# Rebalancing the second LayerNorm's final scale, gain and bias steps across the Vector, Scalar and Pool engines, with a reordered schedule of the deferred steps

A Trainium2 kernel in Tile, reviewed for correctness before it was run.

## The reference

~~~python
import math
import jax, jax.numpy as jnp
from jax import lax
import numpy as np
D_MODEL = 1024
BATCH = 1
SEQ = 1024
DEPTH = 1
HEAD_DIM = 64
RET_HEADS = 8
ATTN_HEADS = 8
ATTN_KV_HEADS = 2
ATTN_GROUP = ATTN_HEADS // ATTN_KV_HEADS
RET_WIDTH = RET_HEADS * HEAD_DIM
ATTN_WIDTH = ATTN_HEADS * HEAD_DIM
KV_WIDTH = ATTN_KV_HEADS * HEAD_DIM
MIX_WIDTH = RET_WIDTH + ATTN_WIDTH
IN_PROJ_WIDTH = 4 * RET_WIDTH + ATTN_WIDTH + 2 * KV_WIDTH
CHUNK = 128
WINDOW = 128
BLOCK = 128
PLE_DIM = 256
FFN_HIDDEN = ((8 * D_MODEL + 767) // 768) * 256
ALPHA = (2.0 * DEPTH) ** 0.25
BETA = (8.0 * DEPTH) ** -0.25
LN_EPS = 1e-5
GN_EPS = 1e-5
NEG_INF = -1e30
kernel_name = "hybrid_retention_swa_deepnorm_encoder"
def _layer_norm(x, gain, bias):
    xf = x.astype(jnp.float32)
    mu = jnp.mean(xf, axis=-1, keepdims=True)
    var = jnp.mean(jnp.square(xf - mu), axis=-1, keepdims=True)
    return (xf - mu) * lax.rsqrt(var + LN_EPS) * gain.astype(jnp.float32) + bias.astype(jnp.float32)
def _retention_one_direction(q, k, v, log_gamma):
    b, h, s, d = q.shape
    n = s // CHUNK
    q = q.reshape(b, h, n, CHUNK, d)
    k = k.reshape(b, h, n, CHUNK, d)
    v = v.reshape(b, h, n, CHUNK, d)
    idx = jnp.arange(CHUNK, dtype=jnp.float32)
    diff = idx[:, None] - idx[None, :]
    lg = log_gamma[:, None, None]
    decay_in = jnp.where(diff >= 0, jnp.exp(lg * jnp.maximum(diff, 0.0)), 0.0)
    k_decay = jnp.exp(log_gamma[:, None] * (CHUNK - 1.0 - idx)[None, :])
    q_decay = jnp.exp(log_gamma[:, None] * (idx + 1.0)[None, :])
    chunk_decay = jnp.exp(log_gamma * CHUNK)
    scores = jnp.einsum('bhncd,bhnsd->bhncs', q, k) * decay_in[None, :, None]
    y_inner = jnp.einsum('bhncs,bhnse->bhnce', scores, v)
    kv = jnp.einsum('bhnsd,bhnse->bhnde', k * k_decay[None, :, None, :, None], v)
    def step(state, kv_n):
        return state * chunk_decay[None, :, None, None] + kv_n, state
    _, r_prev = lax.scan(step, jnp.zeros((b, h, d, d), q.dtype), jnp.moveaxis(kv, 2, 0))
    r_prev = jnp.moveaxis(r_prev, 0, 2)
    y_cross = jnp.einsum('bhncd,bhnde->bhnce', q * q_decay[None, :, None, :, None], r_prev)
    return (y_inner + y_cross).reshape(b, h, s, d)
def _bidirectional_retention(q, k, v, log_gamma_fwd, log_gamma_bwd, gn_gain, gate):
    b, s, _ = q.shape
    to_heads = lambda t: jnp.transpose(t.astype(jnp.float32).reshape(b, s, RET_HEADS, HEAD_DIM), (0, 2, 1, 3))
    qh, kh, vh = to_heads(q), to_heads(k) * (HEAD_DIM ** -0.5), to_heads(v)
    y_f = _retention_one_direction(qh, kh, vh, log_gamma_fwd)
    flip = lambda t: jnp.flip(t, axis=2)
    y_b = flip(_retention_one_direction(flip(qh), flip(kh), flip(vh), log_gamma_bwd))
    y = y_f + y_b
    mu = jnp.mean(y, axis=-1, keepdims=True)
    var = jnp.mean(jnp.square(y - mu), axis=-1, keepdims=True)
    y = (y - mu) * lax.rsqrt(var + GN_EPS)
    y = jnp.transpose(y, (0, 2, 1, 3)).reshape(b, s, RET_WIDTH) * gn_gain.astype(jnp.float32)
    return y * jax.nn.silu(gate.astype(jnp.float32))
def _alibi_slopes(n_heads):
    return 2.0 ** (-8.0 * (jnp.arange(n_heads, dtype=jnp.float32) + 1.0) / n_heads)
def _windowed_gqa(q, k, v, sink):
    b, s, _ = q.shape
    n = s // BLOCK
    qb = q.astype(jnp.float32).reshape(b, n, BLOCK, ATTN_KV_HEADS, ATTN_GROUP, HEAD_DIM)
    def neighbour_blocks(t):
        tp = jnp.pad(t.astype(jnp.float32).reshape(b, s, ATTN_KV_HEADS, HEAD_DIM),
                     ((0, 0), (BLOCK, BLOCK), (0, 0), (0, 0)))
        tp = tp.reshape(b, n + 2, BLOCK, ATTN_KV_HEADS, HEAD_DIM)
        return jnp.concatenate([tp[:, :-2], tp[:, 1:-1], tp[:, 2:]], axis=2)
    kb, vb = neighbour_blocks(k), neighbour_blocks(v)
    scores = jnp.einsum('bnqhgd,bnshd->bnhgqs', qb, kb) * (HEAD_DIM ** -0.5)
    qi = jnp.arange(BLOCK)
    kj = jnp.arange(3 * BLOCK)
    dist = jnp.abs(kj[None, :] - BLOCK - qi[:, None])
    key_pos = jnp.arange(n)[:, None] * BLOCK - BLOCK + kj[None, :]
    valid = (dist <= WINDOW)[None] & ((key_pos >= 0) & (key_pos < s))[:, None, :]
    slopes = _alibi_slopes(ATTN_HEADS).reshape(ATTN_KV_HEADS, ATTN_GROUP)
    alibi = -slopes[:, :, None, None] * dist.astype(jnp.float32)[None, None]
    scores = jnp.where(valid[None, :, None, None], scores + alibi[None, None], NEG_INF)
    sink_l = sink.astype(jnp.float32).reshape(ATTN_KV_HEADS, ATTN_GROUP)[None, None, :, :, None, None]
    m = jnp.maximum(jnp.max(scores, axis=-1, keepdims=True), sink_l)
    e = jnp.exp(scores - m)
    denom = jnp.sum(e, axis=-1, keepdims=True) + jnp.exp(sink_l - m)
    probs = e / denom
    out = jnp.einsum('bnhgqs,bnshd->bnqhgd', probs, vb)
    return out.reshape(b, s, ATTN_WIDTH)
def setup_inputs(seed: int = 0) -> dict:
    key = jax.random.key(seed)
    ks = jax.random.split(key, 18)
    nrm = lambda k, shape, scale: jax.random.normal(k, shape, jnp.float32) * scale
    base_log2 = -5.0 - jnp.arange(RET_HEADS, dtype=jnp.float32)
    return {
        "x": nrm(ks[0], (BATCH, SEQ, D_MODEL), 1.0),
        "p": nrm(ks[1], (DEPTH, BATCH, SEQ, PLE_DIM), 1.0),
        "w_in": nrm(ks[2], (DEPTH, D_MODEL, IN_PROJ_WIDTH), D_MODEL ** -0.5),
        "ret_decay_fwd": base_log2[None] + nrm(ks[3], (DEPTH, RET_HEADS), 0.1),
        "ret_decay_bwd": base_log2[None] + nrm(ks[4], (DEPTH, RET_HEADS), 0.1),
        "ret_gn_gain": 1.0 + nrm(ks[5], (DEPTH, RET_WIDTH), 0.02),
        "attn_sink": nrm(ks[6], (DEPTH, ATTN_HEADS), 0.5),
        "w_out": nrm(ks[7], (DEPTH, MIX_WIDTH, D_MODEL), BETA * MIX_WIDTH ** -0.5),
        "ln1_gain": 1.0 + nrm(ks[8], (DEPTH, D_MODEL), 0.02),
        "ln1_bias": nrm(ks[9], (DEPTH, D_MODEL), 0.02),
        "w_ffn_gate": nrm(ks[10], (DEPTH, D_MODEL, FFN_HIDDEN), D_MODEL ** -0.5),
        "w_ffn_up": nrm(ks[11], (DEPTH, D_MODEL, FFN_HIDDEN), D_MODEL ** -0.5),
        "w_ffn_down": nrm(ks[12], (DEPTH, FFN_HIDDEN, D_MODEL), BETA * FFN_HIDDEN ** -0.5),
        "w_ple_proj": nrm(ks[13], (DEPTH, PLE_DIM, D_MODEL), BETA * PLE_DIM ** -0.5),
        "w_ple_gate": nrm(ks[14], (DEPTH, D_MODEL, D_MODEL), D_MODEL ** -0.5),
        "ln2_gain": 1.0 + nrm(ks[15], (DEPTH, D_MODEL), 0.02),
        "ln2_bias": nrm(ks[16], (DEPTH, D_MODEL), 0.02),
    }
def reference(x, p, w_in, ret_decay_fwd, ret_decay_bwd, ret_gn_gain, attn_sink, w_out,
              ln1_gain, ln1_bias, w_ffn_gate, w_ffn_up, w_ffn_down, w_ple_proj, w_ple_gate,
              ln2_gain, ln2_bias):
    split_points = [RET_WIDTH, 2 * RET_WIDTH, 3 * RET_WIDTH, 4 * RET_WIDTH,
                    4 * RET_WIDTH + ATTN_WIDTH, 4 * RET_WIDTH + ATTN_WIDTH + KV_WIDTH]
    h = x.astype(jnp.float32)
    for i in range(DEPTH):
        u = jnp.einsum('bsd,de->bse', h, w_in[i].astype(jnp.float32))
        rq, rk, rv, rg, aq, ak, av = jnp.split(u, split_points, axis=-1)
        lg_f = jnp.log1p(-jnp.exp2(ret_decay_fwd[i].astype(jnp.float32)))
        lg_b = jnp.log1p(-jnp.exp2(ret_decay_bwd[i].astype(jnp.float32)))
        y_ret = _bidirectional_retention(rq, rk, rv, lg_f, lg_b, ret_gn_gain[i], rg)
        y_att = _windowed_gqa(aq, ak, av, attn_sink[i])
        mix = jnp.einsum('bse,ed->bsd', jnp.concatenate([y_ret, y_att], axis=-1),
                         w_out[i].astype(jnp.float32))
        h = _layer_norm(ALPHA * h + mix, ln1_gain[i], ln1_bias[i])
        g = jnp.einsum('bsd,df->bsf', h, w_ffn_gate[i].astype(jnp.float32))
        up = jnp.einsum('bsd,df->bsf', h, w_ffn_up[i].astype(jnp.float32))
        ffn = jnp.einsum('bsf,fd->bsd', jax.nn.silu(g) * up, w_ffn_down[i].astype(jnp.float32))
        ple = jnp.einsum('bsr,rd->bsd', p[i].astype(jnp.float32), w_ple_proj[i].astype(jnp.float32))
        ple_gate = jax.nn.sigmoid(jnp.einsum('bsd,de->bse', h, w_ple_gate[i].astype(jnp.float32)))
        h = _layer_norm(ALPHA * h + ffn + ple_gate * ple, ln2_gain[i], ln2_bias[i])
    return h.astype(x.dtype)
_drawn_inputs = setup_inputs
def setup_inputs(seed=0):
    import zlib
    import numpy as np
    out = dict(_drawn_inputs(seed))
    spreads = {}
    factors = {'ret_gn_gain': 8.0,
     'attn_sink': 8.0,
     'ln1_gain': 2.96,
     'ln1_bias': 2.809,
     'ln2_gain': 2.864,
     'ln2_bias': 2.858}
    for name, (base, spread) in spreads.items():
        noise = np.random.default_rng([zlib.crc32(name.encode()), seed]).standard_normal(out[name].shape)
        drawn = base * np.exp(spread * noise) if base else spread * noise
        out[name] = __import__('jax').numpy.asarray(drawn.astype(out[name].dtype))
    for name, factor in factors.items():
        out[name] = (out[name] * factor).astype(out[name].dtype)
    return out
~~~

## The kernel before

This version passed the check below.

Parts that the change does not touch are left out, as marked.

~~~python
import concourse.bass as bass
import concourse.tile as tile
from concourse import mybir
F32 = mybir.dt.float32
F32R = mybir.dt.float32r
AF = mybir.ActivationFunctionType
ALU = mybir.AluOpType
AX = mybir.AxisListType
PSUM = bass.MemoryType.PSUM
P = 128
S = 1024
D = 1024
KT = D // P
NT = S // P
HF = 512
NPAIR = 4
HID = 2816
NHID = HID // P
ALPHA = 2.0 ** 0.25
EPS = 1e-5
NKT = 3 * P
WARM = 7
NSC = 4
C_ID, C_DP, C_DN = 0, 128, 256
C_QF, C_QB, C_BASE = 384, 512, 640
C_KF, C_KB, C_MH, C_TWO, C_BD = 1024, 1025, 1026, 1027, 1028
C_W = 1030
C_MF, C_MB = 1030, 1158
def layer(tc, xT, xn, w_first, w_mt, w_rv, w_out, w_pg, w_pe, pT, w_gu, w_dn,
          consts, dec_b, dec_c, sink, gng, lnp, out):
    nc = tc.nc
    act, dve, pool, pe, sp = nc.scalar, nc.vector, nc.gpsimd, nc.tensor, nc.sync
    import contextlib
    es = contextlib.ExitStack()
    ent = es.enter_context
    cp = ent(tc.tile_pool(name="cp", bufs=1))
    ps = ent(tc.tile_pool(name="ps", bufs=2, space=PSUM))
    cstack = ent(contextlib.ExitStack())
    big = cstack.enter_context(tc.tile_pool(name="big", bufs=1))
    wp = cstack.enter_context(tc.tile_pool(name="wp", bufs=4))
# ... lines 41 to 44 left out
    def bank(tag, shape=(P, HF)):
        return ps.tile(list(shape), F32, tag=tag, bufs=NB[tag], name=nm("b" + tag))
    NB = {"mm": 2, "s": 2, "t": 2, "o": 2}
# ... lines 48 to 52 left out
    def split(raw, hi, lo):
        act.activation(hi, raw, AF.Copy)
        dve.tensor_tensor(lo, raw, hi.bitcast(F32), ALU.subtract)
    def mm3(o, lh, ll, rh, rl, start, stop):
# ... lines 57 to 60 left out
    def cmm(key, *args, **kw):
        ins = pe.matmul(*args, **kw)
        if key in last:
            tc.add_manual_dep(ins.ins, last[key], mybir.DependencyInfo(
                mybir.DependencyClass.NoSync, mybir.DependencyReason.DATA), reason="accumulation order")
        last[key] = ins.ins.name
    def rawt(w):
        return wp.tile([P, w], F32, tag="raw", bufs=2, name=nm("raw"))
    def unit(src, pl=None, tag="w", cut=1):
        r = rawt(HF)
        sp.dma_start(r, src)
        t = (pl or wp).tile([P, 2, HF], F32R, tag=tag, bufs=4, name=nm("w"))
        split(r, t[:, 0, :], t[:, 1, :])
        return t
    def unit2(src, pl=None, tag="w"):
# ... lines 76 to 78 left out
        for i in range(2):
            t = (pl or wp).tile([P, 2, HF], F32R, tag=tag, bufs=4, name=nm("w"))
# ... lines 81 to 83 left out
    def big16(shape=(P, 2, 2, S)):
        return big.tile(list(shape), F32R, tag="H", bufs=4, name=nm("H"))
    bp = cstack.enter_context(contextlib.ExitStack())
    bpool = bp.enter_context(tc.tile_pool(name="bp", bufs=1))
    def bt(shape, tag, bufs=None, dt=F32):
        return bpool.tile(list(shape), dt, tag=tag, bufs=bufs, name=nm(tag))
    zero = bt([P, HF], "sq", 1, mybir.dt.bfloat16)
    pool.memset(zero, 0.0)
    zb = bank("o")
    for _ in range(WARM):
# ... lines 94 to 101 left out
    with tc.manual_schedule(engines={mybir.EngineType.DVE, mybir.EngineType.SP}):
        for kt in range(KT):
# ... lines 104 to 107 left out
            if kt == 0:
# ... lines 109 to 114 left out
                def first_w(j):
                    wt_ = wp.tile([P, 2, HF], F32R, tag="w", bufs=4, name=nm("w"))
# ... lines 117 to 120 left out
                wf = [first_w(0)]
            else:
                if kt % 2 == 0:
                    wf = unit2(w_first[kt // 2])
# ... lines 125 to 131 left out
            xs.append(xt)
            for m, h in ([(m, h) for m in range(4) for h in range(2)] if kt else [(m, h) for h in range(2) for m in range(4)]):
                sl = slice(h * HF, (h + 1) * HF)
                mm3(st[m, h], w[:, 0, m * P:(m + 1) * P], w[:, 1, m * P:(m + 1) * P],
                    xt[:, 0, sl], xt[:, 1, sl], kt == 0, kt == KT - 1)
    cst = cp.tile([P, C_W], F32, name="cst")
    sp.dma_start(cst, consts[:, 0:C_W])
    masks = cp.tile([P, 2, P], mybir.dt.bfloat16, name="masks")
    mraw = bt([P, 2, P], "sq", 1)
    sp.dma_start(mraw, consts[:, C_MF:C_MF + 2 * P].rearrange("p (a b) -> p a b", a=2))
    pool.tensor_copy(masks, mraw)
    ident = cst[:, C_ID:C_ID + P]
    skb = cp.tile([P, 8], F32, name="skb")
    sp.dma_start(skb, sink.partition_broadcast(P))
    gn = cp.tile([P, 4], F32, name="gn")
    sp.dma_start(gn, gng)
    rr = cp.tile([P, 24], F32, name="rr")
# ... lines 149 to 151 left out
    lt = cp.tile([P, 4, 24], F32, name="lt")
    t_, u_, d_, m_ = (lt[:, i, :] for i in range(4))
    pool.tensor_tensor(t_, cst[:, C_TWO:C_TWO + 1].to_broadcast([P, 24]), rr, ALU.pow)
    dve.tensor_scalar(u_, t_, -1.0, 1.0, ALU.mult, ALU.add)
    act.activation(rr, u_, AF.Ln)
    dve.tensor_scalar(d_, u_, 1.0, None, ALU.subtract)
# ... lines 158 to 160 left out
    dve.reciprocal(m_, d_)
    dve.tensor_tensor(rr, rr, m_, ALU.mult)
    lg = cp.tile([P, 24], F32, name="lg")
    dve.scalar_tensor_tensor(lg, rr, -1.0, t_, ALU.mult, ALU.mult)
    kd = cp.tile([P, 2, 8], F32, name="kd")
    act.activation(kd[:, 0, :], lg[:, 0:8], AF.Exp, scale=cst[:, C_KF:C_KF + 1])
    act.activation(kd[:, 1, :], lg[:, 8:16], AF.Exp, scale=cst[:, C_KB:C_KB + 1])
    cd = cp.tile([P, 8], F32, name="cd")
    act.activation(cd, lg[:, 16:24], AF.Exp, scale=float(P))
    def slope(i, g):
        return 2.0 ** -(i + 4 * g + 1)
    def ev_rk(b, rk, h):
        act.activation(rk[:, h * HF:(h + 1) * HF], b, AF.Copy, scale=0.125)
    def ev_rq(b, rq, h):
        dve.tensor_copy(rq[:, h * HF:(h + 1) * HF], b)
    def ev_aq(b, qs, h, i):
        sl = slice(h * HF, (h + 1) * HF)
        for g in range(2):
            sc_ = 0.125 / slope(i, g)
            a = slice(64 * g, 64 * g + 64)
            z = slice(64 * (1 - g), 64 * (1 - g) + 64)
            act.activation(qs[g][a, sl], b[a], AF.Copy, scale=sc_)
            dve.scalar_tensor_tensor(qs[g][z, sl], b[a], sc_, qs[g][a, sl].bitcast(F32), ALU.mult, ALU.subtract)
    def new_pair():
        return (bt([P, S], "rkq", 3), bt([P, S], "rkq", 3),
# ... lines 186 to 189 left out
    for g in range(2):
        pool.memset(kz[g][64 * (1 - g):64 * (1 - g) + 64, :].bitcast(F32), 0.0)
    for h in range(2):
        ev_aq(st[0, h], pairs[0][2], h, 0)
    for h in range(2):
        sl = slice(h * HF, (h + 1) * HF)
        b = st[1, h]
        for g in range(2):
            a = slice(64 * g, 64 * g + 64)
            z = slice(64 * (1 - g), 64 * (1 - g) + 64)
            act.activation(k1[g][a, sl], b[a], AF.Copy)
            dve.tensor_tensor(kz[g][a, sl], b[a], k1[g][a, sl].bitcast(F32), ALU.subtract)
            act.activation(k1[g][z, sl], b[a], AF.Copy)
    for h in range(2):
        ev_rk(st[2, h], pairs[0][0], h)
# ... lines 205 to 240 left out
    def av_turn(h):
        tb = bank("t", (P, 4, P))
        for j in range(4):
            pe.transpose(tb[:, j, :], avt[h][:, j * P:(j + 1) * P], ident)
        act.activation(av[:, 4 * h:4 * h + 4, :], tb, AF.Copy)
    rv = bt([P, NT, HF], "rv")
    def proj_rv():
        wr = []
        def load(kt):
            r = rawt(HF)
            sp.dma_start(r, w_rv[kt])
            t = big.tile([P, 2, HF], F32R, tag="A", bufs=8, name=nm("A")) if kt < 6 else \
# ... lines 253 to 256 left out
        def step(t, kt):
# ... lines 258 to 262 left out
            if kt == KT - 1:
                if t % 2:
                    dve.tensor_copy(rv[:, t, :], b)
                else:
                    act.activation(rv[:, t, :], b, AF.Copy)
        return [lambda kt=kt: load(kt) for kt in range(KT)], \
            [lambda t=t, kt=kt: step(t, kt) for t in range(NT) for kt in range(KT)]
    class Retention:
        def __init__(self, i, y):
# ... lines 272 to 276 left out
            for d, c in ((0, C_QF), (1, C_QB)):
                act.activation(self.qd[:, d, :], cst[:, c:c + P], AF.Exp, scale=lg[:, 16 + 4 * d + i:17 + 4 * d + i])
            self.dt = bt([P, 2, P], "dt")
            for h in range(2):
                e = bt([P, 2, P], "sq", 1)
                act.activation(e[:, 0, :], cst[:, C_DP:C_DP + P], AF.Exp, scale=lg[:, 2 * i + h:2 * i + h + 1])
                act.activation(e[:, 1, :], cst[:, C_DN:C_DN + P], AF.Exp, scale=lg[:, 8 + 2 * i + h:9 + 2 * i + h])
                pool.tensor_tensor(e, e, masks, ALU.mult)
                pool.tensor_tensor(self.dt[:, h, :], e[:, 0, :], e[:, 1, :], ALU.add)
        def keys(self, q):
            i = self.i
# ... lines 288 to 292 left out
            for d in range(2):
                dve.tensor_tensor(
                    kdec[:, d].rearrange("p n (h e) -> p n h e", h=2),
                    tb.rearrange("p n (h e) -> p n h e", h=2),
                    kd[:, d, 2 * i:2 * i + 2].unsqueeze(1).unsqueeze(3).to_broadcast([P, 2, 2, 64]),
                    ALU.mult)
        def kv(self, q):
            b = bank("t", (P, 2, 2, P))
# ... lines 301 to 305 left out
            for d in range(2):
                j0, j1 = js[d][0], js[d][-1] + 1
                dve.tensor_tensor(
                    self.A[d][:, 2 * q + j0 - d:2 * q + j1 - d, :].rearrange("p n (h e) -> p n h e", h=2),
                    b[:, d, j0:j1, :].rearrange("p n (h e) -> p n h e", h=2),
                    cst[:, C_BD:C_BD + 2].unsqueeze(1).unsqueeze(3).to_broadcast([P, j1 - j0, 2, 64]), ALU.mult)
        def scan(self):
            i, A = self.i, self.A
            for n in range(1, 7):
                dve.scalar_tensor_tensor(A[0][:, n, :], A[0][:, n - 1, :], cd[:, i:i + 1], A[0][:, n, :],
                                         ALU.mult, ALU.add)
                k = 6 - n
                dve.scalar_tensor_tensor(A[1][:, k, :], A[1][:, k + 1, :], cd[:, 4 + i:5 + i], A[1][:, k, :],
                                         ALU.mult, ALU.add)
        def scores(self, hh):
            pt = self.pt[hh] = bt([P, 2, 4, P], "pt")
# ... lines 322 to 327 left out
            for h in range(2):
                dve.tensor_tensor(pt[:, h], bb[h], self.dt[:, h, :].unsqueeze(1).to_broadcast([P, 4, P]), ALU.mult)
            qq = self.qq[hh] = bt([P, 2, 4, P], "qq")
            for d in range(2):
                dve.tensor_tensor(qq[:, d], self.rq[:, hh * HF:(hh + 1) * HF].rearrange("p (n c) -> p n c", n=4),
                                  self.qd[:, d, :].unsqueeze(1).to_broadcast([P, 4, P]), ALU.mult)
        def out(self, hh, js):
            i = self.i
# ... lines 336 to 338 left out
            for j in js:
# ... lines 340 to 345 left out
                if len(cr) == 2:
# ... lines 347 to 349 left out
                    pe.matmul(o[:, j, :], *cr[1], start=False, stop=True)
                else:
                    for h in range(2):
                        e = slice(64 * h, 64 * h + 64)
                        pe.matmul(o[:, j, e], cr[0][0], cr[0][1][:, e], start=True, stop=False)
                        inner(h, False, True)
        def norm(self, hh):
# ... lines 357 to 361 left out
            dve.scalar_tensor_tensor(ym, sm[:, 0, :].unsqueeze(2).to_broadcast([P, 8, 64]), 1.0 / 64, og,
                                     ALU.mult, ALU.add)
            sq = bt([P, 8, 64], "sq", 1)
            act.activation(sq, ym, AF.Square)
            dve.tensor_reduce(sm[:, 1, :], sq, AX.X, ALU.add)
            dve.tensor_scalar(sm[:, 1, :], sm[:, 1, :], 1.0 / 64, EPS, ALU.mult, ALU.add)
            pool.tensor_tensor(sm[:, 2, :], sm[:, 1, :], cst[:, C_MH:C_MH + 1].to_broadcast([P, 8]), ALU.pow)
            dve.tensor_tensor(ym, ym, sm[:, 2, :].unsqueeze(2).to_broadcast([P, 8, 64]), ALU.mult)
        def turn(self, hh):
            ymf = self.ym[hh].rearrange("p (n h) e -> p n (h e)", h=2)
            tb = bank("t", (P, 4, P))
            for j in range(4):
                pe.transpose(tb[:, j, :], ymf[:, j, :], ident)
            act.activation(self.y[:, hh * HF:(hh + 1) * HF].rearrange("p (n c) -> p n c", n=4), tb, AF.Copy,
                           scale=gn[:, self.i:self.i + 1])
    def span(n):
        return max(n - 1, 0), min(n + 2, NT)
    class Attention:
# ... lines 380 to 382 left out
        def scores(self, n):
# ... lines 384 to 393 left out
            for g in range(2):
                pool.tensor_copy(sc[g][:, nk:nk + 1], skb[:, 2 * i + g:2 * i + g + 1])
            for g in range(2):
                b = bank("s")
                pe.matmul(b[:, :nk], qs[g][:, qc], k1[g][:, lo * P:hi * P], start=True, stop=False)
                pe.matmul(b[:, :nk], qs[g][:, qc], kz[g][:, lo * P:hi * P], start=False, stop=True)
                dve.tensor_tensor_reduce(sc[g][:, :nk], cst[:, tc0:tc0 + nk], b[:, :nk], slope(i, g),
                                         skb[:, 2 * i + g:2 * i + g + 1], ALU.add, ALU.max, st_[:, 0, j, g:g + 1])
            dve.tensor_scalar(st_[:, 1, j, :], st_[:, 0, j, :], -1.0, None, ALU.mult)
            for g in range(2):
                act.activation(sc[g][:, :nk + 1], sc[g][:, :nk + 1], AF.Exp, bias=st_[:, 1, j, g:g + 1],
                               accum_out=st_[:, 2, j, g:g + 1])
            dve.reciprocal(st_[:, 3, j, :], st_[:, 2, j, :])
            for g in range(2):
                dve.tensor_scalar(sc[g][:, :nk], sc[g][:, :nk], st_[:, 3, j, g:g + 1], None, ALU.mult)
        def turn(self, n):
            lo, hi = span(n)
            self.pt[n] = []
            for g in range(2):
# ... lines 413 to 415 left out
                p_ = bt([P, 3, P], "ptr", 4)
                act.activation(p_[:, :hi - lo, :], tb[:, :hi - lo, :], AF.Copy)
                self.pt[n].append(p_)
        def values(self, n):
# ... lines 420 to 427 left out
            if j == 3:
                act.activation(self.half(hh), self.o[hh], AF.Copy)
        def half(self, hh):
            return self.y[:, hh * HF:(hh + 1) * HF].rearrange("p (n c) -> p n c", n=4)
    ys = [None] * 8
    def ytile(k):
        ys[k] = big.tile([P, S], F32, tag="A", bufs=8, name=nm("y"))
        return ys[k]
    def project(i):
        hold = {}
        def get(k):
            if k not in hold:
                if k < 2:
                    hold[k] = bt([P, S], "rkq", 3)
                else:
                    hold[k] = [bt([P, S], "aq", 3, F32R) for _ in range(2)]
                if len(hold) == 3:
# ... lines 445 to 449 left out
    def gate(i):
        def f(b, h):
            s = bt([P, HF], "sq", 1)
            sl = slice(h * HF, (h + 1) * HF)
            act.activation(s, b, AF.Silu)
            dve.tensor_tensor(ys[2 * i][:, sl], ys[2 * i][:, sl], s, ALU.mult)
        return mtile(10 + i, f)
    def run(steps, total):
        shares = steps.count(None)
        done = n = 0
        for f in steps:
            if f is None:
                n += 1
                take(total * n // shares - done)
                done = total * n // shares
            else:
                f[0](*f[1:])
    F = None
    with tc.manual_schedule(engines={mybir.EngineType.PE}):
# ... lines 469 to 476 left out
        K, C, N = (lambda q: (r.keys, q)), (lambda q: (r.kv, q)), (lambda q: (r.norm, q))
        Q, X = (lambda q: (r.scores, q)), (lambda q: (r.turn, q))
        Y = lambda hh, k: (r.out, hh, (2 * k, 2 * k + 1))
# ... lines 480 to 492 left out
    cpool = cstack.enter_context(tc.tile_pool(name="cpool", bufs=1, reuse_waits="tile"))
    def ct(shape, tag, bufs=None, dt=F32):
        return cpool.tile(list(shape), dt, tag=tag, bufs=bufs, name=nm(tag))
# ... lines 496 to 503 left out
    def load_ln(k):
# ... lines 505 to 509 left out
        return r
    accs, stts = [], []
    def load_x(t):
        if t == 2 or t >= 4:
            xr = [ct([P, HF], "sg", 2) for _ in range(2)]
        else:
            r = rawt(D)
            xr = [r[:, h * HF:(h + 1) * HF] for h in range(2)]
# ... lines 518 to 520 left out
    def zpart(t, h, b, xr):
        dve.scalar_tensor_tensor(accs[t][:, h * HF:(h + 1) * HF], xr[h], ALPHA, b, ALU.mult, ALU.add)
        ln_stats(t, h)
    def ln_stats(t, h):
        dve.bn_stats(stts[t][:, 6 * h:6 * h + 6], accs[t][:, h * HF:(h + 1) * HF])
    def ln_rstd(t, parts=None):
        stt = stts[t]
        dve.bn_aggr(stt[:, 12:14], stt[:, 0:12] if parts is None else parts)
        dve.tensor_scalar(stt[:, 14:15], stt[:, 13:14], EPS, None, ALU.add)
        pool.tensor_tensor(stt[:, 15:16], stt[:, 14:15], cst[:, C_MH:C_MH + 1], ALU.pow)
    def ln1_apply(t):
        stt = stts[t]
        ln_rstd(t)
        dve.scalar_tensor_tensor(accs[t], accs[t], stt[:, 12:13], ln1[0], ALU.subtract, ALU.mult)
        dve.scalar_tensor_tensor(accs[t], accs[t], stt[:, 15:16], ln1[1], ALU.mult, ALU.add)
    HB = {}
    def hslot(i, j):
        HB[i, j] = ct([P, 2, 4, HF], ("h0a", "h0b", "h2", "h3")[2 * j + i], dt=F32R)
    def to_hT(t):
        tt = slice((t % 4) * P, (t % 4 + 1) * P)
        for q in range(2):
            hh = HB[q, t // 4]
            tb = bank("to"[q], (P, 4, P))
            for j in range(4):
                k = 4 * q + j
                pe.transpose(tb[:, j, :], accs[t][:, k * P:(k + 1) * P], ident)
            act.activation(hh[:, 0, :, tt], tb, AF.Copy)
            dve.tensor_tensor(hh[:, 1, :, tt], tb, hh[:, 0, :, tt].bitcast(F32), ALU.subtract)
        act.activation(accs[t], accs[t], AF.Copy, scale=ALPHA)
    wo = []
    for kt in range(4):
        wo.append(unit2(w_out[kt], *((wp, "w") if kt < 2 else (cpool, "u"))))
    for kt in range(4):
        if kt % 2 == 0:
# ... lines 555 to 564 left out
    def new_acc():
        accs.append(big.tile([P, D], F32, tag="A", bufs=8, name=nm("acc")))
        stts.append(ct([P, 16], "stt", 8))
    bs = {(t, h): bank(ring[2 * t + h]) for t in range(4) for h in range(2)}
    for kt in range(KT):
# ... lines 570 to 596 left out
    dr = ent(tc.tile_pool(name="dr", bufs=1, space=bass.MemoryType.DRAM))
    zd = dr.tile([NT, P, D], F32, name="zd")
    ad = dr.tile([NHID // 2, 4, P, 2, HF], F32, name="ad")
# ... lines 600 to 604 left out
    def load_pg(h):
        r = []
        for k in range(4):
            r += unit2(w_pg[h, k], *((wp, "w") if k % 2 == 0 else (cpool, "u")))
        return r
    def ple(h, half, wpg, side=()):
        sl = slice(h * HF, (h + 1) * HF)
        bg = [bank(("mm", "s")[k // 2]) for k in range(4)]
        for kt in range(KT):
            hh = HB[kt // 4, half]
            for k in range(4):
                tt = slice(k * P, (k + 1) * P)
                mm3(bg[k], hh[:, 0, kt % 4, tt], hh[:, 1, kt % 4, tt], wpg[kt][:, 0, :], wpg[kt][:, 1, :],
                    kt == 0, kt == KT - 1)
            if kt % 2 and kt // 2 < len(side):
                side[kt // 2]()
        for k in range(4):
# ... lines 622 to 632 left out
            act.activation(sg, bg[k], AF.Sigmoid)
            dve.tensor_tensor(sg, sg, b2, ALU.mult)
            dve.tensor_tensor(accs[t][:, sl], accs[t][:, sl], sg, ALU.add)
    TT, tails = {}, []
    def t_sums():
# ... lines 638 to 651 left out
        def step(n, q):
# ... lines 653 to 660 left out
            elif n == 2:
                less(x, (1, 1), c)
            else:
                less(x, (1, 0), c)
                tails.append((n, x, c))
# ... lines 666 to 687 left out
    RIGHT = {1: HB[0, 0], 2: HB[1, 0], 3: HB[1, 1], 4: TT[4], 5: TT[1], 6: TT[2], 7: TT[3]}
    sarena = big16((P, 8, 2, HF // 2)).bitcast(F32).rearrange("p a b c -> p a (b c)")
    ptags = ("mm", "s", "t", "o")
    def pair_tile():
        return big.tile([P, 2, HF], F32, tag="A", bufs=8, name=nm("ev"))
    stores = []
    class Pair:
# ... lines 695 to 697 left out
        def load(self, m):
            for i in range(2):
                r = rawt(2 * HF) if i == 0 else ct([P, D], "ln", 2)
                sp.dma_start(r, w_gu[2 * self.n + i, m])
                for j in range(2):
                    self.raw[m, i, j] = r[:, j * HF:(j + 1) * HF]
        def s_sums(self, m, part=(0, 1)):
            a = lambda i, j: self.raw[m, i, j]
            s = self.s[m] = [sarena[:, 4 * m + k, :] for k in range(4)]
            if 0 in part:
                pool.tensor_tensor(s[1], a(1, 0), a(1, 1), ALU.add)
                pool.tensor_tensor(s[0], s[1], a(0, 0), ALU.subtract)
            if 1 in part:
                pool.tensor_tensor(s[2], a(0, 0), a(1, 0), ALU.subtract)
                pool.tensor_tensor(s[3], a(0, 1), s[0], ALU.subtract)
        def prep(self, p, m, k):
            src = {1: lambda: self.raw[m, 0, 0], 2: lambda: self.raw[m, 0, 1], 4: lambda: self.raw[m, 1, 1],
                   5: lambda: self.s[m][1], 6: lambda: self.s[m][0], 7: lambda: self.s[m][2],
                   3: lambda: self.s[m][3]}[p]()
            t = wp.tile([P, 2, HF], F32R, tag="w", bufs=4, name=nm("w")) if k % 2 == 0 else ct([P, 2, HF], "u", 4, F32R)
            split(src, t[:, 0, :], t[:, 1, :])
            self.ops[p, m] = t
        def mm(self, p, m):
# ... lines 721 to 725 left out
            for kt in range(4):
                c = slice(kt * P, (kt + 1) * P)
                mm3c(b, w[:, 0, c], w[:, 1, c], r[:, 0, kt, :], r[:, 1, kt, :], first and kt == 0, kt == 3)
        def finish(self, name, m):
            c = self.ev[name]
            if m == 0:
                act.activation(c[:, 0, :], c[:, 0, :], AF.Silu)
            else:
                pool.tensor_tensor(c[:, 1, :], c[:, 0, :], c[:, 1, :], ALU.mult)
        def asum(self, dst, left, right, op):
            pool.tensor_tensor(self.ev[dst][:, 0, :], left, right, op)
        def post(self, p, m, k):
            ev, X, Y, Z = self.ev, self.bank.get((0, m)), self.bank.get((1, m)), self.bank.get((2, m))
# ... lines 739 to 745 left out
            s = lambda name: ev[name][:, 0, :]
            wait = 2 if self.n < NP - 1 else 8
            if p == 1:
                act.activation(get("s1"), X, AF.Copy)
            elif p == 6:
                add("u2", "s1", Y)
            elif p == 2:
                c = get("c11")
                if m == 0:
                    act.activation(c, X, AF.Silu)
                else:
                    dve.tensor_tensor(c, ev["c11"][:, 0, :], X, ALU.mult)
            elif p == 7:
                add("u3", "s1", Y)
# ... lines 760 to 777 left out
    NP = NHID // 2
    gunits = []
    pairs2 = [Pair(n) for n in range(NP)]
    def g_unit(n, p, m, k):
        pr = pairs2[n]
        def prep():
# ... lines 784 to 786 left out
            if p == 1:
                if n:
                    pr.s_sums(m)
                else:
                    pr.s_sums(m, (0,))
                    if m:
                        pr.s_sums(0, (1,))
                        pr.s_sums(1, (1,))
        return prep, lambda: pr.mm(p, m), lambda: pr.post(p, m, k)
    for n in range(NP):
        for p in (1, 6, 5, 2, 7, 4, 3) if n else (1, 2, 6, 5, 7, 4, 3):
            for m in range(2):
                gunits.append(g_unit(n, p, m, len(gunits)))
    SEG = [list(range(0, 5)), list(range(5, NP))]
    AIN = {1: (3, 1), 2: (1, 1), 3: (1, 0), 4: (0, 1), 5: (2, 0), 6: (0, 0), 7: (3, 0)}
    rings = {"op": [], "a": [], "chain": [], "b": []}
    turn = {k: 0 for k in rings}
    def slot(ring):
        r = rings[ring]
        turn[ring] += 1
        return r[(turn[ring] - 1) % len(r)]
    def arena(ring, t, n):
        rings[ring] += [t[:, k] for k in range(n)]
    def arenas_a():
        arena("a", rawt(2 * HF).rearrange("p (a b) -> p a b", a=2), 2)
        arena("a", rawt(2 * HF).rearrange("p (a b) -> p a b", a=2), 2)
        for _ in range(2):
            arena("a", ct([P, 2, HF], "ln", 2), 2)
    def op_arena(t, n=4):
        arena("op", t, n)
    def b_w(n, i, j):
        return w_dn[2 * n + 2 - i][:, (j - 1) * HF:j * HF]
    blk, dops = {}, {}
    def bload(key, ring, n, i, j):
        t = blk[key] = slot(ring)
        sp.dma_start(t, b_w(n, i, j))
        return t
    def badd(t, n, i, j):
        pool.dma_start(t, b_w(n, i, j), accum_op=ALU.add)
    def dload(p, n):
        c, m = AIN[p]
        t = blk["A", p, n] = slot("a")
        sp.dma_start(t, ad[n, c, :, m, :])
        if p == 1:
            bload(("T", n), "chain", n, 1, 1)
        elif p == 2:
            bload(("B", p, n), "b", n, 2, 1)
        elif p == 3:
            bload(("B", p, n), "b", n, 2, 2)
        elif p == 7:
            badd(bload(("B", p, n), "b", n, 1, 2), n, 2, 2)
        elif p == 5:
            badd(blk["T", n], n, 1, 2)
        elif p == 6:
            badd(blk["T", n], n, 2, 2)
        elif p == 4:
            badd(blk["T", n], n, 2, 1)
    def dprep(p, n):
        ops = []
        for x in (blk["A", p, n], blk["T", n] if p in (1, 5, 6, 4) else blk["B", p, n]):
            t = slot("op")
            split(x, t[:, 0, :], t[:, 1, :])
            ops.append(t)
        dops[p, n] = ops
    dbank, behind = {}, []
    def dmm(p, n, k, ts, first, stop):
        a, b = dops[p, n]
        for t in ts:
            c = slice(t * P, (t + 1) * P)
            mm3c(dbank[k][t], a[:, 0, c], a[:, 1, c], b[:, 0, :], b[:, 1, :], first, stop)
    hs = [slice(h * HF, (h + 1) * HF) for h in range(2)]
    accd, R, later = [], [], []
    def load_acc():
        accd.append(big.tile([P, D], F32, tag="A", bufs=8, name=nm("acc")))
        sp.dma_start(accd[-1], zd[len(accd) - 1])
    def pop():
        for f in later.pop(0):
            f()
    def half(t, h):
        return accd[t][:, hs[h]]
    def addto(t, h, b, op=ALU.add, done=False):
        if done and t > 5:
            dve.tensor_tensor_reduce(half(t, h), half(t, h), b, 1.0, 0.0, op, ALU.add, stts[t][:, h:h + 1])
            return
        dve.tensor_tensor(half(t, h), half(t, h), b, op)
        if done:
            pending.append((t, h))
    LAST = 3
    pending = []
    def take_stats():
        while pending:
            t, h = pending.pop(0)
            dve.bn_stats(stts[t][:, 6 * h:6 * h + 6], half(t, h))
    def var(t):
        stt = stts[t]
        if t <= 5:
            dve.bn_aggr(stt[:, 12:14], stt[:, 0:12])
            if t > 3:
                dve.tensor_scalar(stt[:, 12:13], stt[:, 12:13], -1.0, None, ALU.mult)
        else:
            dve.tensor_scalar(stt[:, 12:13], stt[:, 0:1], stt[:, 1:2], -1.0 / D, ALU.add, ALU.mult)
            for h in range(2):
                act.activation(ct([P, HF], "sg", 2), half(t, h), AF.Square, bias=stt[:, 12:13],
                               accum_out=stt[:, 2 + h:3 + h])
    def rstd(t):
        stt = stts[t]
        if t > 5:
            dve.tensor_scalar(stt[:, 13:14], stt[:, 2:3], stt[:, 3:4], 1.0 / D, ALU.add, ALU.mult)
        dve.tensor_scalar(stt[:, 14:15], stt[:, 13:14], EPS, None, ALU.add)
        pool.tensor_tensor(stt[:, 15:16], stt[:, 14:15], cst[:, C_MH:C_MH + 1], ALU.pow)
    def center(t):
        for h in range(2):
            x = half(t, h)
            dve.scalar_tensor_tensor(x, x, stts[t][:, 12:13], ln2[0][:, hs[h]], ALU.subtract, ALU.mult)
    def scale(t):
        for h in range(2):
            x = half(t, h)
            dve.scalar_tensor_tensor(x, x, stts[t][:, 15:16], ln2[1][:, hs[h]], ALU.mult, ALU.add)
            sp.dma_start(out[t][:, hs[h]], x)
    def ln2_steps(t):
        x, stt = accd[t], stts[t]
        def first():
            rstd(t)
            pool.tensor_tensor(stt[:, 11:12], stt[:, 15:16], stt[:, 12:13], ALU.mult)
        def second():
            act.activation(x, x, AF.Identity, bias=stt[:, 11:12], scale=stt[:, 15:16])
        def third():
            (dve if t < 7 else pool).tensor_tensor(x, x, ln2[0], ALU.mult)
            pool.dma_start(x, ln2[1], accum_op=ALU.add)
        return first, second, third, lambda: sp.dma_start(out[t], x)
    def tail(products):
        bs = dbank[len(SEG) - 1, GRP[4]]
        for t in range(4):
            products(t)
            addto(t, 0, bs[t], done=True)
            take_stats()
            var(t)
            rstd(t)
            center(t)
            scale(t)
            if t < 2:
                outs.pop(0)()
    outs = []
    GRP = {1: 0, 2: 0, 5: 1, 3: 1, 6: 2, 7: 2, 4: 2}
    def dpost(p, s, t):
        last = s == len(SEG) - 1
        b = dbank[s, GRP[p]][t]
        if p == 1:
            if s == 0:
                if t % 2 == 0:
                    R.append([wp.tile([P, 2, HF], F32, tag="w", bufs=4, name=nm("R")) for _ in range(2)])
                act.activation(R[t // 2][0][:, t % 2], b, AF.Copy)
            else:
                r, n = (x[:, t % 2] for x in R[t // 2])
                dve.tensor_tensor(r, r, b, ALU.add)
                act.activation(n, r, AF.Copy, scale=-1.0)
                for tt, h, x in ((t, 0, r), (t + 4, 1, n), (t, 1, n)):
                    later.append([lambda o=half(tt, h), x=x: pool.dma_start(o, x, accum_op=ALU.add)])
        elif p == 2:
            addto(t + 4, 0, b, done=last)
            if last and t == 3:
                take_stats()
        elif p == 5:
            addto(t, 1, b)
        elif p == 6:
            addto(t + 4, 1, b, ALU.subtract)
        elif p == 3:
            addto(t + 4, 1, b, done=last)
            if last and t == 3:
                take_stats()
                for u in range(4, NT):
                    var(u)
                s4, s5, s6, s7 = (ln2_steps(u) for u in range(4, NT))
                later.append([s4[0], s5[0]])
                later.append([s4[1], s5[1], s6[0], s4[2]])
                later.append([s6[1], s5[2], s7[0]])
                later.append([s7[1], s6[2], s4[3]])
                later.append([s7[2], s5[3]])
                behind.append(take_stats)
                outs.extend([s6[3], s7[3]])
        elif p == 7:
            addto(t, 1, b, ALU.subtract, done=last)
        else:
            addto(t, 0, b)
    seq = [(1, 0), (5, 0), (2, 0), (3, 0), (6, 0), (1, 1), (7, 0), (2, 1), (4, 0), (5, 1), (6, 1), (3, 1), (7, 1), (4, 1)]
    which = {(0, 0): 0, (0, 1): 1, (0, 2): 0, (1, 0): 1, (1, 1): 1, (1, 2): 0}
    sets = (("s", "t"), ("o", "mm"))
    dunits = []
    def d_units(p, s):
        k, first, grp, last = (s, GRP[p]), p in (1, 5, 6), SEG[s], (p, s) == seq[-1]
        def mm(n):
            if first and n == grp[0]:
                tg = sets[which[k]]
                dbank[k] = [bank(tg[t // 2]) for t in range(4)]
            if not last:
                dmm(p, n, k, range(4), first and n == grp[0], n == grp[-1])
            elif n == grp[-1]:
                def products(t):
                    for q in grp:
                        dmm(p, q, k, [t], False, q == n)
                tail(products)
        def post(n):
            if n == grp[-1] and not last:
                for t in range(4):
                    dpost(p, s, t)
                if (p, s) == seq[-2]:
                    for f in behind:
                        f()
        for n in grp:
            dunits.append((lambda n=n: dload(p, n), lambda n=n: dprep(p, n), lambda n=n: mm(n), lambda n=n: post(n)))
    for p, s in seq:
        d_units(p, s)
    NG, ND = len(gunits), len(dunits)
    ln2 = []
    done = [0, 0, 0]
    def ahead(what, upto):
        units = gunits if what == 2 else dunits
        while done[what] < min(upto, len(units)):
            units[done[what]][what % 2]()
            done[what] += 1
    def load_ln2():
        for j in range(2):
            g = ct([P, D], "u", 4)
            sp.dma_start(g, lnp[2 + j].partition_broadcast(P))
            ln2.append(g)
    def d_step(k):
        dunits[k][2]()
        dunits[k][3]()
        if later and k < ND - 6:
            pop()
        while stores and stores[0][0] <= NG + k:
            stores.pop(0)[1]()
        pa = min(10, 5 + k // 3)
        ahead(0, k + 1 + pa + 4)
        ahead(1, k + 1 + pa)
        if k in (2, 3, 4, 5, 8, 9, 10, 11):
            load_acc()
        if k == ND - 24:
            load_ln2()
    ET = mybir.EngineType
    with tc.manual_schedule(engines={ET.PE, ET.DVE, ET.Activation, ET.Pool, ET.SP}):
        ahead(2, 4)
        for k in range(NG):
            gunits[k][1]()
            gunits[k][2]()
            ahead(2, k + 1 + min(8, 4 + k))
            while stores and stores[0][0] <= k:
                stores.pop(0)[1]()
            j = k + 1 - NG
            if j == -6:
                arenas_a()
                op_arena(ct([P, 4, 2, HF], "h0a", dt=F32R))
                op_arena(big16((P, 4, 2, HF)))
                op_arena(big16((P, 4, 2, HF)))
                arena("chain", ct([P, 8, HF], "h0b"), 8)
            if j == -4:
                op_arena(big16((P, 4, 2, HF)))
                arena("b", big.tile([P, 8, HF], F32, tag="H", bufs=4, name=nm("H")), 8)
            if j >= -6:
                ahead(0, j + 7)
            if j >= -4:
                ahead(1, j + 5)
        arena("chain", ct([P, 8, HF], "h2"), 8)
        op_arena(ct([P, 4, 2, HF], "h3", dt=F32R), 4)
        rings["op"] += [ct([P, 2, HF], "u", 4, F32R) for _ in range(2)]
        for k in range(ND):
            d_step(k)
    es.close()
def const_table():
    import numpy as np
    c = np.zeros((P, C_MB + P), np.float32)
    s = np.arange(P, dtype=np.float32)[:, None]
    k = np.arange(P, dtype=np.float32)[None, :]
    c[:, C_ID:C_ID + P] = np.eye(P)
    c[:, C_DP:C_DP + P] = np.maximum(k - s, 0)
    c[:, C_DN:C_DN + P] = np.maximum(s - k, 0)
    c[:, C_MF:C_MF + P] = k >= s
    c[:, C_MB:C_MB + P] = k <= s
    c[:, C_BD:C_BD + 2] = np.arange(2)[None, :] == (s // 64)
    c[:, C_QF:C_QF + P] = k + 1
    c[:, C_QB:C_QB + P] = P - k
    d = np.abs(np.arange(NKT, dtype=np.float32)[None, :] - P - s)
    c[:, C_BASE:C_BASE + NKT] = np.where(d <= P, -d, np.float32(-1e33))
    c[:, C_KF] = P - 1 - s[:, 0]
    c[:, C_KB] = s[:, 0]
    c[:, C_MH] = -0.5
    c[:, C_TWO] = 2.0
    return c
def kernel(**inputs):
    import numpy as np
    import concourse.bacc as bacc
    from concourse.bass_utils import run_bass_kernel_spmd
    a = {k: np.asarray(v) for k, v in inputs.items()}
    w = a["w_in"][0]
    RQ, RK, RV, RG, AQ, AK, AV = 0, 512, 1024, 1536, 2048, 2560, 2688
# ... lines 1082 to 1121 left out
    for k, v in arrays.items():
        v = np.ascontiguousarray(v)
        feed["in_" + k] = v
        args[k] = nc.dram_tensor("in_" + k, v.shape, mybir.dt.from_np(v.dtype), kind="ExternalInput").ap()
    args["out"] = nc.dram_tensor("out_y", (NT, P, D), F32, kind="ExternalOutput").ap()
# ... lines 1127 to 1131 left out
~~~

## The change

The end of the kernel is bound by Vector engine work on the second LayerNorm. For the first three row tiles, the change moves the second half's final multiply by the reciprocal deviation to the Scalar engine and the bias add to Pool, leaving the Vector engine free for the next tile. The gain multiply of row tile 6 also moves to Pool, beside that of tile 7. It is issued one deferred step later so that Pool handles the two tiles together.

~~~diff
--- before.py
+++ after.py
@@ -900,9 +900,13 @@
             dve.scalar_tensor_tensor(x, x, stts[t][:, 12:13], ln2[0][:, hs[h]], ALU.subtract, ALU.mult)
     def scale(t):
         for h in range(2):
             x = half(t, h)
-            dve.scalar_tensor_tensor(x, x, stts[t][:, 15:16], ln2[1][:, hs[h]], ALU.mult, ALU.add)
+            if h and t < LAST:
+                act.activation(x, x, AF.Copy, scale=stts[t][:, 15:16])
+                pool.tensor_tensor(x, x, ln2[1][:, hs[h]], ALU.add)
+            else:
+                dve.scalar_tensor_tensor(x, x, stts[t][:, 15:16], ln2[1][:, hs[h]], ALU.mult, ALU.add)
             sp.dma_start(out[t][:, hs[h]], x)
     def ln2_steps(t):
         x, stt = accd[t], stts[t]
         def first():
@@ -910,9 +914,9 @@
             pool.tensor_tensor(stt[:, 11:12], stt[:, 15:16], stt[:, 12:13], ALU.mult)
         def second():
             act.activation(x, x, AF.Identity, bias=stt[:, 11:12], scale=stt[:, 15:16])
         def third():
-            (dve if t < 7 else pool).tensor_tensor(x, x, ln2[0], ALU.mult)
+            (dve if t < 6 else pool).tensor_tensor(x, x, ln2[0], ALU.mult)
             pool.dma_start(x, ln2[1], accum_op=ALU.add)
         return first, second, third, lambda: sp.dma_start(out[t], x)
     def tail(products):
         bs = dbank[len(SEG) - 1, GRP[4]]
@@ -959,10 +963,10 @@
                 s4, s5, s6, s7 = (ln2_steps(u) for u in range(4, NT))
                 later.append([s4[0], s5[0]])
                 later.append([s4[1], s5[1], s6[0], s4[2]])
                 later.append([s6[1], s5[2], s7[0]])
-                later.append([s7[1], s6[2], s4[3]])
-                later.append([s7[2], s5[3]])
+                later.append([s7[1], s4[3]])
+                later.append([s6[2], s7[2], s5[3]])
                 behind.append(take_stats)
                 outs.extend([s6[3], s7[3]])
         elif p == 7:
             addto(t, 1, b, ALU.subtract, done=last)
~~~

## The check

The check is the build for the chip, then a run in the instruction-level simulator with its race detector on. The run must end, and the outputs must be finite and agree with the reference within bounds. The ways it can end:

A. it passes
B. a data race: two accesses to the same memory (SBUF, PSUM or DRAM) that nothing orders, a PSUM bank conflict among them
C. a semaphore race: a wait that different increments can meet, or an increment or clear that is not ordered with a wait and can change what the wait sees
D. deadlock or hang: instructions wait on each other for ever, whether the build finds the cycle, the simulator stops, or the run times out
E. NaN or inf turns up in an output or on the way
F. wrong values: finite, but they differ from the reference by more than the check allows
G. a read of memory that was never written or still holds another tile's data, or an access out of bounds
H. the build refuses the kernel: no space, an operand or instruction that the hardware rules do not allow, or a check of the builder such as low-precision accumulation
I. the chip stops the program with an error

## The review, before the run

**New chain in `scale(t)`.** For `h == 1` and t = 0, 1, 2, the half tile now passes through four engines.
- `center(t)` writes it on DVE.
- `act.activation(x, x, AF.Copy, scale=stts[t][:, 15:16])` reads and writes it.
- `pool.tensor_tensor(x, x, ln2[1][:, hs[h]], ALU.add)` reads and writes it.
- `sp.dma_start(out[t][:, hs[h]], x)` reads it.

All are ordinary accesses to `accd[t]`, so Tile orders each pair with a semaphore. The ACT scalar comes from the Pool `pow` in `rstd(t)`, a plain read-after-write on `stts[t]`. Column 15 is not rewritten afterwards. `LAST = 3` is defined in the enclosing function before `tail` runs.

**Arithmetic.** The old line computed x·rstd + bias, and the new pair computes the same with one intermediate fp32 rounding. For t ≤ 3, `center` has already subtracted the mean and applied the gain. `var` negates column 12 only for t > 3, so the sign convention is intact. The bias slice matches the half.

**Legality.** `AF.Copy` with a per-partition scale is already used in `Retention.turn` (`scale=gn[:, self.i:self.i + 1]`). In-place Copy is already used in `to_hT`. The Pool add has SBUF fp32 operands only, of shape [128, 512], and no PSUM operand. Copy is one of the filler functions that the Trainium skill's "ScalarE: Activation LUTs" page places in every table set.

**Engine order and deadlock.** The block is under `manual_schedule` for all five engines, so code order is queue order.
- In the tail, Pool runs pow(0), add(0), pow(1), add(1), pow(2), add(2), pow(3).
- add(t) waits for ACT(t), which waits for DVE center(t) and pow(t). Both are earlier in code order.
- pow(t+1) waits for DVE statistics, which do not depend on add(t).
- SP stores wait only on earlier work, so every edge points backward in program order and no cycle exists.

**Deferred list.** ND = 7·5 + 7·6 = 77.
- (1,1) ends at k = 30 and pushes 12 entries, popped at k = 30 to 41.
- (3,1) ends at k = 64 and pushes 5 entries, popped at k = 64 to 68. All are below ND − 6 = 71. The number of entries is unchanged, so nothing is left unpopped.
- s6[0] runs at 65, s6[1] at 66, s6[2] at 68. s7[0] runs at 66, s7[1] at 67, s7[2] at 68. Each chain stays in order.
- s4[3] follows s4[2], and s5[3] follows s5[2]. The stores in `outs` (s6[3], s7[3]) run in the tail at k = 76, after both accumulating DMAs were issued.

**Accumulating DMA.** For t = 6, `pool.dma_start(x, ln2[1], accum_op=ALU.add)` now follows a Pool multiply instead of a DVE multiply. Sharing the issuing engine does not establish completion, but Tile tracks the tile dependency. Tile 7 already used this pattern in the passing version. The DMAs for tiles 6 and 7 have different destinations and only read `ln2[1]`. The relative order and count of both Pool and SP DMAs are unchanged.

**Slots, uninitialised reads and PSUM.** No tile is allocated, resized or moved. `load_ln2` runs at k = 53, before the first use of `ln2`. Its two `"u"` tiles and the two given to the op ring fit the four slots. All eight `load_acc` calls are done by k = 11. The change touches no bank, and the tail's PSUM reads stay in `addto` on DVE.

**Other traffic on the half tiles.** The earlier accumulating DMAs into `half(t, 1)` pop by k = 41. The final `addto(t, 1, ...)` of p = 7 is at k = 70, and its statistics are taken by `behind` before the tail. The new writes come after all of these.

**Least trusted place.** The DVE → ACT → Pool → SP handoff on `half(t, 1)`, with the scalar arriving from Pool, deserves the least trust. It is covered by tile dependencies, and the remaining cost is time, including possible contention on the port that DVE and Pool share.

Chances: A 0.94, B 0.01, C 0.01, D 0.01, E 0.005, F 0.01, G 0.005, H 0.01, I 0.00.

Forecast: A

## The result

The version passed the check. It also gave the right result on a Trainium2 chip.

## An earlier try

An earlier version of this change was refused by the build:

~~~text
ValueError: I-9424: Engine Pool is invalid for TensorScalarPtr instruction. Must be DVE. A scalar_tensor_tensor runs only on the Vector engine (DVE), and the compiler refuses the program. Use nc.vector.scalar_tensor_tensor
  line 997, in <lambda>: dunits.append((lambda n=n: dload(p, n), lambda n=n: dprep(p, n), lambda n=n: mm(n), lambda n=n: post(n)))
  line 988, in mm: tail(products)
  line 927, in tail: scale(t)
  line 904, in scale: (pool if h and t < LAST else dve).scalar_tensor_tensor(x, x, stts[t][:, 15:16], ln2[1][:, hs[h]], ALU.mult,
~~~

From that version to this one:

~~~diff
--- before.py
+++ after.py
@@ -895,20 +895,23 @@
         dve.tensor_scalar(stt[:, 14:15], stt[:, 13:14], EPS, None, ALU.add)
         pool.tensor_tensor(stt[:, 15:16], stt[:, 14:15], cst[:, C_MH:C_MH + 1], ALU.pow)
     def center(t):
         for h in range(2):
             x = half(t, h)
             dve.scalar_tensor_tensor(x, x, stts[t][:, 12:13], ln2[0][:, hs[h]], ALU.subtract, ALU.mult)
     def scale(t):
         for h in range(2):
             x = half(t, h)
-            (pool if h and t < LAST else dve).scalar_tensor_tensor(x, x, stts[t][:, 15:16], ln2[1][:, hs[h]], ALU.mult,
-                                                                   ALU.add)
+            if h and t < LAST:
+                act.activation(x, x, AF.Copy, scale=stts[t][:, 15:16])
+                pool.tensor_tensor(x, x, ln2[1][:, hs[h]], ALU.add)
+            else:
+                dve.scalar_tensor_tensor(x, x, stts[t][:, 15:16], ln2[1][:, hs[h]], ALU.mult, ALU.add)
             sp.dma_start(out[t][:, hs[h]], x)
     def ln2_steps(t):
         x, stt = accd[t], stts[t]
         def first():
             rstd(t)
             pool.tensor_tensor(stt[:, 11:12], stt[:, 15:16], stt[:, 12:13], ALU.mult)
         def second():
             act.activation(x, x, AF.Identity, bias=stt[:, 11:12], scale=stt[:, 15:16])
         def third():
~~~

## Which parts matter

Each of these was run through the same check:

- the change without its part at lines 904 to 904 (from `dve.scalar_tensor_tensor(x, x, stts[t][:, 15:16], ln2[1][:, hs[h]], AL`) of the kernel before: passed the check
- the change without its part at lines 914 to 914 (from `(dve if t < 7 else pool).tensor_tensor(x, x, ln2[0], ALU.mult)`) of the kernel before: passed the check
- the change without its part at lines 963 to 964 (from `later.append([s7[1], s6[2], s4[3]])`) of the kernel before: passed the check

## Why

**The split in `scale(t)`.** Whether the engine accepts the instruction comes first, because the earlier try failed there. That try called `scalar_tensor_tensor` on Pool for `h and t < LAST`, and the build refused it with "Must be DVE". The checked version keeps the fused form on DVE and splits the moved case into two calls:
- `act.activation(x, x, AF.Copy, scale=stts[t][:, 15:16])`
- `pool.tensor_tensor(x, x, ln2[1][:, hs[h]], ALU.add)`

Both forms already stand in the passing kernel. `Retention.turn` gives ACT Copy a column as its scale. `s_sums` runs `pool.tensor_tensor(s[1], a(1, 0), a(1, 1), ALU.add)` on HF-wide tiles.

**Order inside one tile.** `center(t)` on DVE, the Copy on ACT, the add on Pool and the store on SP all access `half(t, 1)`. The scalar in column 15 comes from the Pool `pow` in `rstd(t)`. These are visible reads and writes of tiles, so Tile sets the waits.

**Queue order.** `manual_schedule` covers all five engines, so the code order fixes each queue. `tail` calls `rstd(t)`, `center(t)`, `scale(t)` in that order, so `pow(t)` stands ahead of `add(t)` on Pool. The add waits for the Copy, and the Copy waits for `pow(t)` and `center(t)`, both earlier in the code. Tile takes the dependencies from the same code order, so an add written ahead of `pow(t)` and the Copy would not wait for that Copy: it would be ordered before it, which gives wrong values and not a cycle. That slip was not run.

**Numbers.** For t ≤ 3, `center` has subtracted the mean and applied the gain, so x·rstd + bias remains. The split keeps the multiply first. Adding the bias before the Copy would have multiplied the bias by rstd as well, a finite wrong value (not run).

**The moved deferred step.** There are 7·5 + 7·6 = 77 D units. Unit (3,1) ends at k = 64 and pushes five entries, popped at k = 64 to 68. The new order runs these steps:

| Step | k |
|---|---|
| s6[0] | 65 |
| s6[1] | 66 |
| s6[2] | 68 (was 67) |
| s7[2] | 68 |

The stores s6[3] and s7[3] sit in `outs` and run in `tail` at k = 76, so both still follow the bias DMAs. The guard is `if later and k < ND - 6`, which stops at k = 70. The list had room for seven entries. An eighth would never have been popped, and a bias step left there would give wrong output (not run).

**The multiply of tile 6.** With `t < 6`, tile 6 takes the Pool path that tile 7 took before. The multiply and `pool.dma_start(x, ln2[1], accum_op=ALU.add)` touch the same x, and Tile makes the DMA wait for the multiply. The order of the accumulating DMAs among tiles 4 to 7 does not change.

**What the runs decide.** The whole change passed the check and gave the right result on the chip. It also passed with any one of its three parts left out, so in this check no single part is needed by the other two. The refused try shows that the engine of the fused operation was a real limit.

**What stays open.** No time is printed, so whether the rebalancing makes the kernel faster is not shown. The wait on each handoff is inferred from the code and from Tile's tracking; no trace of it is shown.

## On a chip

The simulator's pass left real arithmetic and timing to the chip. The printed chip result settles the values but gives no time. By the Trainium skill's "SBUF — State Buffer" page, a DVE instruction with two SBUF inputs and a Pool instruction that reads SBUF block one another on the shared port, so the new Pool add may cost DVE time; this rests on that page and the code, and no measurement is shown.

## The review in hindsight

The forecast was right. The deciding step was the engine-order paragraph: "Both are earlier in code order." It placed `pow(t)` and `center(t)` ahead of the Copy and the add, the order from which Tile takes the dependencies that give the right values. The pop count, with s6[2] at k = 68 and the stores in the tail, closed the other risk.

One argument was thin. "The Pool add has SBUF fp32 operands only" does not by itself make an instruction legal on Pool. The refused try had the same kind of operands, in SBUF and fp32, and the build still rejected it because `scalar_tensor_tensor` belongs to DVE. The better ground was already in the code: `s_sums` uses `pool.tensor_tensor` with `ALU.add` on tiles of the same width in the version that passed.

## What to carry to other kernels

When work moves to another engine, check that the engine accepts that very operation, not only that its operands lie in memory it can reach; an existing call of the same form on the same engine, in a version that passed, is good evidence. Under a manual schedule, write out each engine's queue and confirm that every wait points to something earlier in the code. When a deferred step moves to a later entry, count the pops up to the guard and place the step's consumer after it.
